# A change to a kernel

A Trainium2 kernel in raw Bass. Each change is traced through the code before it is run; then its result is given, and at the end why.

## The inputs

From the reference program:

~~~python
D_MODEL = 1024
BATCH = 1
SEQ = 512
DEPTH = 1
HEAD_DIM = 64
N_HEADS_NSA = 8
N_KV_NSA = 2
GROUP_NSA = N_HEADS_NSA // N_KV_NSA
N_HEADS_DIL = 8
ROPE_THETA = 500000.0
ROPE_DIM = HEAD_DIM // 4
CMP_BLOCK = 32
CMP_STRIDE = 16
CMP_HIDDEN = 256
SLC_BLOCK = 64
SLC_TOPK = 16
WIN_NSA = 512
DIL_CONFIGS = ((128, 1), (512, 4), (2048, 16))
BAND_BLOCK = 128
SLC_CHUNK = 64
N_EXPERTS = 32
TOP_K = 4
D_FF = D_MODEL
SWIGLU_LIMIT = 7.0
SWIGLU_ALPHA = 1.702
RMS_EPS = 1e-6
NEG_INF = -1e30
FORCE_SCORE = 1e9
Q_NSA = N_HEADS_NSA * HEAD_DIM
KV_NSA = N_KV_NSA * HEAD_DIM
Q_DIL = N_HEADS_DIL * HEAD_DIM
MIX_WIDTH = Q_NSA + Q_DIL
IN_WIDTHS = (Q_NSA, KV_NSA, KV_NSA, KV_NSA, KV_NSA, KV_NSA, KV_NSA, 3 * N_HEADS_NSA, Q_DIL, Q_DIL, Q_DIL)
IN_WIDTH = sum(IN_WIDTHS)
IN_SPLITS = tuple(int(s) for s in np.cumsum(IN_WIDTHS)[:-1])
SCALE = HEAD_DIM ** -0.5
kernel_name = "hybrid_nsa_dilated_moe_layer"
_drawn_inputs = setup_inputs
def setup_inputs(seed: int = 0) -> dict:
    key = jax.random.key(seed)
    ks = jax.random.split(key, 26)
    f32 = jnp.float32
    L = DEPTH
    def nrm(k, shape, scale):
        return jax.random.normal(k, shape, f32) * scale
    def gain(k, shape):
        return 1.0 + 0.05 * jax.random.normal(k, shape, f32)
    start = jax.random.randint(ks[2], (BATCH, 1), 0, 2048, jnp.int32)
    return {
        "x": nrm(ks[0], (BATCH, SEQ, D_MODEL), 1.0),
        "c": nrm(ks[1], (BATCH, D_MODEL), 1.0),
        "positions": start + jnp.arange(SEQ, dtype=jnp.int32)[None, :],
        "w_ada": nrm(ks[3], (L, D_MODEL, 6 * D_MODEL), D_MODEL ** -0.5),
        "b_ada": nrm(ks[4], (L, 6 * D_MODEL), 0.02),
        "g_pre_mix": gain(ks[5], (L, D_MODEL)),
        "g_post_mix": gain(ks[6], (L, D_MODEL)),
        "g_pre_ffn": gain(ks[7], (L, D_MODEL)),
        "g_post_ffn": gain(ks[8], (L, D_MODEL)),
        "w_in": nrm(ks[9], (L, D_MODEL, IN_WIDTH), D_MODEL ** -0.5),
        "cmp_pos": nrm(ks[10], (L, CMP_BLOCK, HEAD_DIM), 0.1),
        "w_cmp_k1": nrm(ks[11], (L, CMP_BLOCK * HEAD_DIM, CMP_HIDDEN), (CMP_BLOCK * HEAD_DIM) ** -0.5),
        "w_cmp_k2": nrm(ks[12], (L, CMP_HIDDEN, HEAD_DIM), CMP_HIDDEN ** -0.5),
        "w_cmp_v1": nrm(ks[13], (L, CMP_BLOCK * HEAD_DIM, CMP_HIDDEN), (CMP_BLOCK * HEAD_DIM) ** -0.5),
        "w_cmp_v2": nrm(ks[14], (L, CMP_HIDDEN, HEAD_DIM), CMP_HIDDEN ** -0.5),
        "g_out_nsa": gain(ks[15], (L, Q_NSA)),
        "g_out_dil": gain(ks[16], (L, Q_DIL)),
        "w_o": nrm(ks[17], (L, MIX_WIDTH, D_MODEL), MIX_WIDTH ** -0.5),
        "w_router": nrm(ks[18], (L, D_MODEL, N_EXPERTS), D_MODEL ** -0.5),
        "b_router": nrm(ks[19], (L, N_EXPERTS), 0.01),
        "w_up": nrm(ks[20], (L, N_EXPERTS, D_MODEL, 2 * D_FF), D_MODEL ** -0.5),
        "b_up": nrm(ks[21], (L, N_EXPERTS, 2 * D_FF), 0.02),
        "w_down": nrm(ks[22], (L, N_EXPERTS, D_FF, D_MODEL), D_FF ** -0.5),
        "b_down": nrm(ks[23], (L, N_EXPERTS, D_MODEL), 0.02),
    }
def setup_inputs(seed=0):
    import zlib
    import numpy as np
    out = dict(_drawn_inputs(seed))
    spreads = {}
    factors = {'b_up': 6.024, 'b_down': 8.0}
    for name, (base, spread) in spreads.items():
        noise = np.random.default_rng([zlib.crc32(name.encode()), seed]).standard_normal(out[name].shape)
        drawn = base * np.exp(spread * noise) if base else spread * noise
        out[name] = __import__('jax').numpy.asarray(drawn.astype(out[name].dtype))
    for name, factor in factors.items():
        out[name] = (out[name] * factor).astype(out[name].dtype)
    return out
~~~

## The kernel

This version passes the check below. Parts that the changes do not touch are left out, as marked.

~~~python
from contextlib import ExitStack
import numpy as np
import concourse.bass as bass
from concourse import mybir
ALU = mybir.AluOpType
ACT = mybir.ActivationFunctionType
AX = mybir.AxisListType
F32 = mybir.dt.float32
BF16 = mybir.dt.bfloat16
I32 = mybir.dt.int32
U32 = mybir.dt.uint32
P = 128
SEQ = 512
D = 1024
NT = SEQ // P
KT = D // P
HD = 64
# ... lines 18 to 22 left out
SLOTS = 64
LIMIT = 7.0
ALPHA = 1.702
N_SLC, N_WIN, N_DIL = 0, 1, 2
MAGIC = 12582912.0
PAD_ROW = 1024
C_ID, C_IOTA, C_TRI, C_MB, C_MULT, C_CM, C_CV, C_US = 0, 128, 256, 384, 896, 1408, 1536, 1664
C_INVF, C_SEL4, C_RT, C_HALF, C_PADH, C_NEGP, C_I32 = 1792, 1800, 1801, 1849, 1850, 1851, 1852
C_ALL = 1884
def shape_constants():
# ... lines 33 to 40 left out
        mult = (dist >= 0) * ((dist <= 128).astype(int) + (dist % 4 == 0) + (dist % 16 == 0))
# ... lines 42 to 55 left out
    half = p // SLOTS
# ... lines 57 to 61 left out
def hybrid_layer(nc, a, out):
# ... lines 63 to 74 left out
    with ExitStack() as ctx:
        W_ALL = 53200
        arena = ctx.enter_context(nc.sbuf_tensor("arena", [P, W_ALL], F32))
        ps = ctx.enter_context(nc.psum_tensor("ps", [P, 8, 512], F32))
        def sem(name):
            return ctx.enter_context(nc.semaphore(name))
        def take(at, *shape, parts=P, dt=F32):
            n = int(np.prod(shape))
            v = arena[0:parts, at:at + (n if dt in (F32, I32, U32) else n // 2)]
            if dt != F32:
                v = v.bitcast(dt)
            if len(shape) > 1:
                names = "abcd"[:len(shape)]
                v = v.rearrange(f"p ({' '.join(names)}) -> p {' '.join(names)}",
                                **{k: s for k, s in zip(names[1:], shape[1:])})
            return v
        def bc(ap, axis, n):
            v = ap.unsqueeze(axis)
            shape = list(v.shape)
            shape[axis] = n
            return v.broadcast_to(shape)
        A_AT, B_AT, D_AT, P_AT = [0, 16384], [8192, 24576], 32768, 40960
        upw = [[take(at[par], KT, 2, 512) for at in (A_AT, B_AT)] for par in range(2)]
        dnw = take(D_AT, 2, 2, 2, D)
        stage = [take(0, NT, 512), take(2048, NT, 512)]
        xn = take(0, NT, D)
        kdup = take(4096, NT, 6, 2, HD)
# ... lines 102 to 108 stand in the diff
        xs = take(36864, NT, D)
# ... lines 110 to 115 stand in the diff
        bias_b = take(26624, 3, 3 * D, parts=32, dt=BF16)
        cur = [P_AT]
        def put(*shape, parts=P, dt=F32):
            n = int(np.prod(shape))
            v = take(cur[0], *shape, parts=parts, dt=dt)
            cur[0] += n if dt in (F32, I32, U32) else (n + 1) // 2
            return v
        cf = put(C_ALL)
        ident = cf[:, C_ID:C_ID + P]
        identb, trib, usb, onesb = [put(P, dt=BF16) for _ in range(4)]
        mb_b = put(512, dt=BF16)
# ... lines 127 to 145 left out
        gate_all, row_all = put(68), put(68)
        xg_in = cf[:, C_MB:C_MB + 512]
        gate_c, idxs_c = put(1), put(1, dt=I32)
        assert cur[0] <= W_ALL, cur[0]
        cur[0] = small_end
# ... lines 151 to 158 stand in the diff
        cvec, ctmp = put(KT), put(3, KT)
# ... lines 160 to 170 stand in the diff
        mrow = pbuf[:, 2:4, :]
        rope_t = ptb[:, 0:2, :].rearrange("p a (b c) -> p (a b) c", c=256)
        silu_c = ptb[:, 2, 0:KT * 32].rearrange("p (j n) -> p j n", n=32)
        zero = pbuf[:, 3, :]
        diag = pbuf[:, 0, :].rearrange("p (a b) -> p a b", b=P)
# ... lines 176 to 179 left out
        maskb = take(17152, NT, 32, dt=BF16)
        cnt, nch = take(17216, 32), take(17248, 32)
        scan = [take(17280, 48), take(17344, 48)]
        flat_e = take(17408, NT, 32)
        prod = take(17664, 16, 32)
# ... lines 185 to 191 stand in the diff
        at_ring = {item: n for n, item in enumerate(RING)}
        IN_COLS = [(0, 512), (512, 1024), (1024, 1304), (1304, 1816), (1816, 2328), (2328, 2840)]
        def ring_view(n):
            kind, m = RING[n]
            v = ring[n % 2]
            if kind == "c1":
# ... lines 198 to 210 stand in the diff
        vt_ps, vt_sb, row_sb, modc_ps, modc_sb = [sem(n) for n in ("vt_ps", "vt_sb", "row_sb", "modc_ps", "modc_sb")]
        chain, achain, pchain = sem("dve_chain"), sem("act_chain"), sem("pool_chain")
        silu_e, silu_ready, trig_in, trig_ready = [sem(n) for n in ("silu_e", "silu_ready", "trig_in", "trig_ready")]
        sumsq, ms_ready, root_ready = [sem(n) for n in ("sumsq", "ms_ready", "root_ready")]
        xn_ready, tile_tr, ev_dve, ev_act = [sem(n) for n in ("xn_ready", "tile_tr", "ev_dve", "ev_act")]
        pj_ps, pj_ev, roped, tg_ps, tg_ev, ab_ready = [
            sem(n) for n in ("pj_ps", "pj_ev", "roped", "tg_ps", "tg_ev", "ab_ready")]
# ... lines 218 to 228 stand in the diff
        gx_in, gx_out = sem("gx_in"), sem("gx_out")
        a_in, b_in = [sem("a_in0"), sem("a_in1")], [sem("b_in0"), sem("b_in1")]
        d_in = [sem("d_in0"), sem("d_in1")]
        biasw_in = [sem("biasw_in0"), sem("biasw_in1")]
        sel_ready, sel_ps, idx_ready, gathered, moved, xg_tr, xgT_ready = [
            sem(n) for n in ("sel_ready", "sel_ps", "idx_ready", "gathered", "moved", "xg_tr", "xgT_ready")]
        up_a, up_b, glu_ready, sig_ready, act_ready, act_tr, actT_ready, dn_a, dn_b, y_ready, scattered, turn = [
            sem(n) for n in ("up_a", "up_b", "glu_ready", "sig_ready", "act_ready", "act_tr", "actT_ready", "dn_a", "dn_b",
                             "y_ready", "scattered", "pool_turn")]
        fin_in, fin_ready, out_done, tail_chain = [sem(n) for n in ("fin_in", "fin_ready", "out_done", "tail_chain")]
        PJ = {n: NT * n for n in range(6)}
        GROUPS = [("qraw", j) for j in range(4)] + [("qrot", j) for j in range(4)] + \
                 [("dup", j) for j in range(6)] + [("kwin", j) for j in range(2)] + \
# ... lines 242 to 249 stand in the diff
            sp.dma_start(cf[:, :], consts[:, :]).then_inc(consts_in, 16)
            sp.dma_start(cvec[:, :], c_d.rearrange("a (p j) -> (a p) j", j=KT)).then_inc(c_in, 16)
            vecs = [("b_ada", 48), ("g_pre_mix", 8), ("g_post_mix", 8), ("g_pre_ffn", 8), ("g_post_ffn", 8),
                    ("g_out_nsa", 4), ("g_out_dil", 4)]
            row = 0
            for name, n in vecs:
                sp.dma_start(vr[row:row + n, :], a[name].rearrange("l (r q) -> (l r) q", q=P)).then_inc(vec_in, 16)
                row += n
            sp.dma_start(cposr, a["cmp_pos"][0].rearrange("(m s) d -> m (s d)", s=2)).then_inc(vec_in, 16)
            for i in range(NT):
                sp.dma_start(xs[:, i, :], x_d[i * P:(i + 1) * P, :]).then_inc(x_in, 16)
                if i == 0:
                    sp.dma_start(posi[:, :], pos_d.rearrange("a (i p) -> p (a i)", p=P),
                                 allow_slow_non_contiguous=True).then_inc(pos_in, 16)
                    sp.dma_start(brow[:, :], a["b_router"].broadcast_to([P, 32])).then_inc(brow_in, 16)
# ... lines 265 to 271 stand in the diff
                    slot_used(n - 2)
                if kind == "ada":
                    src = w_ada[:, :, m * 512:(m + 1) * 512]
                elif kind == "in":
                    src = w_in[:, :, IN_COLS[m][0]:IN_COLS[m][1]]
                elif kind == "c1":
                    src = w_c1[m]
                else:
                    src = w_o[:, :, m * 512:(m + 1) * 512]
                sp.dma_start(ring_view(n), src).then_inc(ring_in[n % 2], 16)
# ... lines 282 to 287 left out
            def load_up(y, par, e, dst):
                src = w_up[y][:, bass.ds(e, 1)] if not isinstance(e, int) else w_up[y][:, e:e + 1]
# ... lines 290 to 292 left out
            def load_dn(y, e):
                src = w_dn[y][:, bass.ds(e, 1)] if not isinstance(e, int) else w_dn[y][:, e:e + 1]
                for h in range(2):
                    sp.dma_start(dnw[:, y, h], src[:, :, h].rearrange("p e q n -> p (e q) n")).then_inc(d_in[y], 16)
# ... lines 297 to 303 stand in the diff
            load_up(1, 0, 0, upw[0][1])
            for i in range(NT):
                sp.wait_ge(x2_ready, i + 1)
                sp.dma_start(x2_d[i * P:(i + 1) * P, :], xs[:, i, :]).then_inc(x2_out, 16)
            for i in range(NT):
                sp.wait_ge(xn_ready, NT + i + 1)
                sp.dma_start(xn2_d[2 * i * P:2 * (i + 1) * P, :].rearrange("(p h) n -> p (h n)", h=2), xn2[:, i, :])\
                  .then_inc(xn2_out, 16)
            sp.wait_ge(x2_out, 16 * NT)
# ... lines 313 to 353 left out
        def _(pool):
# ... lines 355 to 359 left out
            for dst, at, n in ((identb, C_ID, P), (trib, C_TRI, P), (usb, C_US, P), (mb_b, C_MB, 512), (cm_b, C_CM, P)):
                pool.tensor_copy(dst, cf[:, at:at + n]).then_inc(bconst, 1)
# ... lines 362 to 365 left out
                if part < 2:
                    pool.tensor_tensor(bias_f[:, :], bias_f[:, :], bias_b[:, part, :], ALU.subtract)\
                        .then_inc(bias_split, 1)
                    pool.wait_ge(bias_split, 2 * part + 2)
# ... lines 370 to 382 stand in the diff
                .then_inc(scattered, 16)
            pool.wait_ge(scattered, 16)
            pool.wait_ge(xn2_out, 16 * NT)
            def gather():
# ... lines 387 to 411 left out
        def _(act_e):
            links = [0]
            def link(ins):
                links[0] += 1
                ins.then_inc(achain, 1)
                act_e.wait_ge(achain, links[0])
# ... lines 418 to 423 stand in the diff
                act_e.wait_ge(sumsq, before + 1)
            act_e.wait_ge(c_in, 16)
            act_e.activation(ctmp[:, 0, :], cvec, ACT.Exp, scale=-1.0).then_inc(silu_e, 1)
# ... lines 427 to 433 left out
            def tile_evac(base, dst, ab):
                for kt in range(1, KT, 2):
                    act_e.wait_ge(tile_tr, base + kt + 1)
                    act_e.activation(dst[:, kt, :], ps[:, kt % 4, :], ACT.Identity, bias=ab[1][:, kt:kt + 1] if ab[1]
                                     is not None else 0.0, scale=ab[0][:, kt:kt + 1]).then_inc(ev_act, 1)
            act_e.wait_ge(ab_ready, 1)
            tile_evac(TILE_H, hT, (ab1[:, 0:8], ab1[:, 8:16]))
            def proj_evac(n):
                for i in range(NT):
# ... lines 443 to 458 left out
                    elif n == 2:
# ... lines 460 to 464 left out
                        act_e.activation(sg[:, i, :], b[:, 256:280], ACT.Exp, scale=-1.0).then_inc(pj_ev, 1)
                    else:
                        act_e.activation(v_dil[:, i, :], b, ACT.Copy).then_inc(pj_ev, 1)
# ... lines 468 to 470 left out
            act_e.activation(gel_u, ps[:, 0, 0:256], ACT.Copy).then_inc(gel_in, 1)
            act_e.wait_ge(gel_in, 2)
            act_e.activation(gel_e, gel_t, ACT.Exp, scale=-2.0 * float(np.sqrt(2.0 / np.pi))).then_inc(gel_out, 1)
# ... lines 474 to 512 stand in the diff
                act_e.activation(xn2[:, i, :], xs[:, i, :], ACT.Square, accum_out=st[:, 0, i:i + 1]).then_inc(sumsq, 1)
            root(NORM_H)
            act_e.wait_ge(ab_ready, 2)
            tile_evac(TILE_2, hT, (ab2[:, 0:8], ab2[:, 8:16]))
            act_e.wait_ge(gx_in, 1)
            act_e.activation(gk, gk, ACT.Exp).then_inc(gx_out, 1)
            def spread(turns):
                act_e.wait_ge(xg_tr, turns)
                for kt in range(KT):
                    src = ps[:, 2, (kt % 4) * P + (kt // 4) * SLOTS:(kt % 4) * P + (kt // 4) * SLOTS + SLOTS]
                    ins = act_e.activation(xgT[:, kt, :], src, ACT.Identity, bias=ab2[:, 8 + kt:9 + kt],
                                           scale=ab2[:, kt:kt + 1])
# ... lines 525 to 542 left out
        def _(v):
            links = [0]
            def link(ins):
                links[0] += 1
                ins.then_inc(chain, 1)
                v.wait_ge(chain, links[0])
            def rstd(norm, n, width):
                ss, ms, rt_, r, t = [st[:, row, 0:n] for row in range(5)]
                v.wait_ge(sumsq, SQ_BEFORE[norm + 1])
                if norm == NORM_Y:
                    link(v.tensor_tensor(ss, ss, st[:, 0, n:2 * n], ALU.add))
                v.tensor_scalar(ms, ss, 1.0 / width, EPS, ALU.mult, ALU.add).then_inc(ms_ready, 1)
                v.wait_ge(root_ready, norm + 1)
                link(v.reciprocal(r, rt_))
                link(v.tensor_tensor(t, r, r, ALU.mult))
                link(v.tensor_tensor(t, t, ms, ALU.mult))
                link(v.tensor_scalar(t, t, -0.5, 1.5, ALU.mult, ALU.add))
                link(v.tensor_tensor(r, r, t, ALU.mult))
# ... lines 561 to 609 left out
            def tile_evac(base, dst, ab):
                for kt in range(0, KT, 2):
                    v.wait_ge(tile_tr, base + kt + 1)
                    v.tensor_scalar(dst[:, kt, :], ps[:, kt % 4, :], ab[0][:, kt:kt + 1],
                                    ab[1][:, kt:kt + 1] if ab[1] is not None else None, ALU.mult,
                                    ALU.add if ab[1] is not None else ALU.bypass).then_inc(ev_dve, 1)
# ... lines 616 to 628 left out
            def group_evac(g):
                kind, j = GROUPS[g]
                v.wait_ge(tg_ps, g + 1)
                b = ps[:, 4 + g % 4, :]
                if kind in ("qraw", "qrot", "qdil"):
                    dst = {"qraw": qraw, "qrot": qrot, "qdil": qdil}[kind][:, j, :]
# ... lines 635 to 640 left out
                else:
                    dst = kslc[:, j - 4, :] if kind == "dup" else kwin[:, j, :] if kind == "kwin" else kdil[:, j, :]
# ... lines 643 to 669 left out
            for q in range(4):
                src = bass.AP(kc.tensor, kc.offset + q * SEQ, [[kc.ap[0][0], P], [2, 16], [16, 31]])
# ... lines 672 to 684 left out
            for g in range(2):
                src = bc(hps[:, :, 64 + 32 * g:96 + 32 * g], 2, 4)
# ... lines 687 to 696 left out
            v.tensor_tensor(p_view, s_view, bc(m32, 2, 32), ALU.add).then_inc(sc_in, 1)
            v.wait_ge(sc_exp, 1)
            link(v.tensor_reduce(l32, p_view, AX.X, ALU.add))
            link(v.reciprocal(l32, l32))
            sg4 = sg.rearrange("p i (h t) -> p i h t", t=3)
            link(v.tensor_tensor(sc8[:, 2], sc8[:, 1], sg4[:, :, :, 0], ALU.mult))
            link(v.tensor_tensor(p_view, p_view, bc(g32, 2, 32), ALU.mult))
            valid = cf[:, C_CV:C_CV + P].rearrange("p (i c) -> p i c", c=32)
            v.tensor_tensor(p_cmp.rearrange("p i (h c) -> p i h c", c=32), p_cmp.rearrange("p i (h c) -> p i h c", c=32),
# ... lines 706 to 714 stand in the diff
            v.wait_ge(modc_sb, 2)
            link(v.scalar_tensor_tensor(out=ab2[:, 0:8], in0=modc[:, 32:40], scalar=1.0, in1=vt[:, 64:72],
                                        op0=ALU.add, op1=ALU.mult))
# ... lines 718 to 778 stand in the diff
                    if n:
                        v.wait_ge(diag_ps, n)
                    for q in range(4):
                        kt = 4 * half + q
                        ins = v.tensor_scalar(diag[:, q, :], ident, modc[:, col + kt:col + kt + 1], None, ALU.mult)
                    ins.then_inc(diag_ready, 1)
                    v.wait_ge(diag_ps, n + 1)
# ... lines 786 to 798 stand in the diff
            for i in range(NT):
                v.tensor_scalar(xn2[:, i, :], xs[:, i, :], st[:, 3, i:i + 1], None, ALU.mult).then_inc(xn_ready, 1)
            tile_evac(TILE_2, hT, (ab2[:, 0:8], ab2[:, 8:16]))
            v.wait_ge(logit_ps, 1)
            link(v.tensor_tensor(lg, ps[:, 4, 0:P].rearrange("p (i e) -> p i e", e=32), bc(brow, 1, NT), ALU.add))
# ... lines 804 to 826 left out
            for s in range(5):
                src, dst = scan[s % 2], scan[(s + 1) % 2]
# ... lines 829 to 934 left out
        def _(pe):
# ... lines 936 to 940 left out
            def arrived(item):
                n = at_ring[item]
                pe.wait_ge(ring_in[n % 2], 16 * (n // 2 + 1))
                return ring_view(n)
# ... lines 945 to 964 left out
            def turn_tiles(base, src, ready, count):
                for kt in range(KT):
                    if kt >= 4:
                        pe.wait_ge((ev_dve, ev_act)[kt % 2], (base + kt - 4) // 2 + 1)
                    for i in range(NT):
                        if kt == 0:
                            pe.wait_ge(ready, count(i))
                        ins = pe.transpose(ps[:, kt % 4, i * P:(i + 1) * P], src[:, i, kt * P:(kt + 1) * P], ident)
                    ins.then_inc(tile_tr, 1)
# ... lines 974 to 987 left out
            def turn_group(g):
                kind, j = GROUPS[g]
                if g >= 4:
                    pe.wait_ge(tg_ev, g - 3)
                for i in range(NT):
                    if kind == "dup":
                        src = kdup[:, i, j].rearrange("p u d -> p (u d)")
                    else:
                        buf = stage[{"qraw": 0, "qrot": 0, "kwin": 1, "qdil": 0, "kdil": 1}[kind]]
                        src = buf[:, i, j * P:(j + 1) * P]
# ... lines 998 to 1053 left out
            for odd in range(2):
                for pair in range(4):
                    h = 2 * pair + odd
                    off = HD * odd
                    for i in range(NT):
                        at = (i % 2) * 256 + h * 32
                        ins = pe.matmul(ps[:, 4 + i // 2, at:at + 32], qraw[off:off + HD, pair, i * P:(i + 1) * P],
                                        kcT[off:off + HD, h // 4, :], start=False, stop=(odd == 1 and pair == 3),
                                        skip_group_check=True)
                if odd == 0:
                    ins.then_inc(row_turn, 1)
                    pe.wait_ge(row_turn, 1)
            ins.then_inc(sc_ps, 1)
            pe.wait_ge(pc_ready, 1)
            for g in range(2):
                for i in range(NT):
# ... lines 1070 to 1106 stand in the diff
                    pe.wait_ge(pt_dve, u + 1)
# ... lines 1108 to 1163 stand in the diff
                    ins = pe.matmul(ps[:, 4, 32 * i:32 * (i + 1)], hT[:, kt, i * P:(i + 1) * P], wr[:, kt, :],
                                    start=(kt == 0), stop=(kt == KT - 1))
            ins.then_inc(logit_ps, 1)
            pe.wait_ge(mask_ready, 1)
# ... lines 1168 to 1190 left out
            with pe.Fori(0, N_EXP // 2) as e2:
                for par in range(2):
# ... lines 1193 to 1195 left out
                    with pe.Fori(0, chunks) as j:
# ... lines 1197 to 1202 left out
                        for y in range(2):
                            pe.wait_ge((a_in, b_in)[y][par], weights_here * 2)
                            for h in range(2):
                                col = 1024 * h + 512 * y
# ... lines 1207 to 1251 left out
~~~

## The check

Each version is built for the chip and then run in the instruction-level simulator with its race detector on. The run must end, and the outputs must be finite and agree with the reference within bounds. A version can fail by a data race, a semaphore race, a deadlock, NaN or inf, wrong values, a read of memory that it has not written, or a refusal by the build. The simulator fills memory that was never written with NaN and refuses most reads of bytes that still belong to an earlier tile.

## Change 1, to the kernel above

~~~diff
--- before.py
+++ after.py
@@ -102,7 +102,7 @@
         ring = [take(8192, 4096), take(12288, 4096)]
         qraw, qrot, qdil, kdil = [take(16384 + 2048 * n, 4, SEQ) for n in range(4)]
         kslc, kwin = take(24576, 2, SEQ), take(25600, 2, SEQ)
-        o_all = take(26624, NT, D)
+        yrows = take(26624, NT, D)
         kc = take(26624, 4, SEQ)
         blk = take(30720, 16, 4, 32)
         hT = take(32768, KT, SEQ)
@@ -110,6 +110,9 @@
         gel_u, gel_t, gel_e = take(0, 256), take(256, 256), take(512, 256)
         hidT, hidv = take(768, 2, P), take(1024, 2, 2, 4, 32)
         p_cmp = take(2048, NT, 256)
+        osq = take(4096, KT, SEQ)
+        probs = take(26624, 4, 2, SEQ)
+        oT = hT
         pcT = take(3072, 2, NT, P)
         w2k, w2v = take(7168, 2, 2, HD), take(7424, 2, HD)
         bias_f = take(4096, 3 * D, parts=32)
@@ -151,8 +154,7 @@
         v_slc, v_win, v_dil = put(NT, P), put(NT, P), put(NT, 512)
         pbuf = put(4, 512)
         ptb = put(3, 512)
-        negm, lsum, osc = put(96), put(24, 4), put(2, 2, 4)
-        otmp = put(2, 4, HD)
+        negm, lsum, scl = put(96), put(96), put(4, 2)
         sg = put(NT, 24)
         vt, modc, posT = put(88), put(48), put(16)
         ab1 = put(16)
@@ -160,11 +162,12 @@
         posi, posf = put(NT, dt=I32), put(NT)
         ang, trig, rk = put(NT, 8), put(2, NT, 8), put(2, NT, 8)
         brow = put(32)
-        st = put(6, 8)
+        st, orstd = put(6, 8), put(8)
         kcT, vc4 = put(2, 32), put(2, HD)
         sc8 = put(3, 4, 8)
         wr, ones_f = put(KT, 32), put(P)
         assert cur[0] <= W_ALL - 1, cur[0]
+        pT = pbuf.rearrange("p (s h) k -> p s h k", h=2)
         gbm = ptb[:, 0:2, :].rearrange("p a b -> p (a b)")
         vr = pbuf[0:88, 0, 0:P]
         cposr = pbuf[0:16, 1, 0:P]
@@ -185,7 +188,7 @@
         gk, gres = take(18176, NT, TOP_K), take(18192, NT, TOP_K)
         gsum = take(18208, NT)
         ghi = take(18216, 3, 16, dt=BF16)
-        xn2 = o_all
+        xn2 = yrows
         yfin, x2fin = take(0, NT, D), take(4096, NT, D)
         RING = [("ada", n) for n in range(4)] + [("in", n) for n in range(6)] + [("c1", 0), ("c1", 1)] + \
                [("ada", n) for n in range(4, 12)] + [("wo", 0), ("wo", 1)]
@@ -198,13 +201,16 @@
                 return v.rearrange("p (m n) -> p m n", n=256)
             w = IN_COLS[m][1] - IN_COLS[m][0] if kind == "in" else 512
             return v[:, 0:KT * w].rearrange("p (k n) -> p k n", n=w)
-        heads = [(ty, h) for ty in range(3) for h in range(8)]
-        UNITS = 4 * len(heads)
-        DIL_U = 4 * 16
+        units = [(ty, pr, i) for pr in range(4) for ty in (N_SLC, N_WIN) for i in range(NT)] + \
+                [(N_DIL, pr, i) for pr in range(4, 8) for i in range(NT)]
+        UNITS, DIL_U = len(units), 32
+        def pair_end(pr):
+            return 8 * (pr + 1) if pr < 4 else DIL_U + 4 * (pr - 3)
+        pair_last = {pair_end(pr) - 1: pr for pr in range(8)}
         consts_in, x_in, vec_in, c_in, pos_in, brow_in, w2_in, bias_in, wr_in = [
             sem(n) for n in ("consts_in", "x_in", "vec_in", "c_in", "pos_in", "brow_in", "w2_in", "bias_in", "wr_in")]
         ring_in = [sem("ring_in0"), sem("ring_in1")]
-        ada_ps, o_scaled, gb_sb, routed = [sem(n) for n in ("ada_ps", "o_scaled", "gb_sb", "routed")]
+        ada_ps, gb_sb, routed = [sem(n) for n in ("ada_ps", "gb_sb", "routed")]
         row_turn = sem("row_turn")
         bconst, zeroed, bias_split, bias_out = [
             sem(n) for n in ("bconst", "zeroed", "bias_split", "bias_out")]
@@ -218,11 +224,12 @@
         gate_e, blk_ready, blk_zero, hid_u, gel_in, gel_out, hid_ready, hid_tr, hid_sb, cv_ps, cv_sb = [
             sem(n) for n in ("gate_e", "blk_ready", "blk_zero", "hid_u", "gel_in", "gel_out", "hid_ready", "hid_tr",
                              "hid_sb", "cv_ps", "cv_sb")]
-        sc_ps, sc_in, sc_exp, pc_ready, pc_tr, pc_sb, oc_ps, oc_sb = [
-            sem(n) for n in ("sc_ps", "sc_in", "sc_exp", "pc_ready", "pc_tr", "pc_sb", "oc_ps", "oc_sb")]
-        qk_done, neg_ready, exp_done, mul_done, tr_done, pt_dve, pt_act, pv_done, o_ev, o_add = [
-            sem(n) for n in ("qk_done", "neg_ready", "exp_done", "mul_done", "tr_done", "pt_dve", "pt_act", "pv_done",
-                             "o_ev", "o_add")]
+        sc_ps, sc_in, sc_exp, pc_ready, pc_tr, pc_sb = [
+            sem(n) for n in ("sc_ps", "sc_in", "sc_exp", "pc_ready", "pc_tr", "pc_sb")]
+        qk_done, neg_ready, exp_done, scl_ready, scaled_act, scaled_pool, tr_done, pt_dve, pt_act, pv_done, o_ev, o_sq = [
+            sem(n) for n in ("qk_done", "neg_ready", "exp_done", "scl_ready", "scaled_act", "scaled_pool", "tr_done",
+                             "pt_dve", "pt_act", "pv_done", "o_ev", "o_sq")]
+        osum_ps, orstd_ready, y_nsa, y_sum = [sem(n) for n in ("osum_ps", "orstd_ready", "y_nsa", "y_sum")]
         diag_ready, diag_ps, wo_ps, x2_ready, x2_out, xn2_out, logit_ps, mask_ready, count_ps, ctab_ready = [
             sem(n) for n in ("diag_ready", "diag_ps", "wo_ps", "x2_ready", "x2_out", "xn2_out", "logit_ps",
                              "mask_ready", "count_ps", "ctab_ready")]
@@ -242,8 +249,8 @@
                  [("qdil", j) for j in range(4)] + [("kdil", j) for j in range(4)]
         at_group = {g: n for n, g in enumerate(GROUPS)}
         NORM_X, NORM_O, NORM_Y, NORM_H, NORM_F = range(5)
-        SQ_BEFORE = [0, 4, 12, 20, 24]
-        TILE_H, TILE_Y, TILE_2 = 0, 8, 16
+        SQ_BEFORE = [0, 4, 4, 12, 16]
+        TILE_H, TILE_2 = 0, 8
         block = ctx.enter_context(nc.Block())
         @block.sync
         def _(sp):
@@ -265,7 +272,7 @@
             def slot_used(n):
                 kind, m = RING[n]
                 done, count = {"ada": (ada_ps, m + 1), "in": (pj_ps, NT * (m + 1)), "c1": (hid_u, 1),
-                               "wo": (wo_ps, NT * (m + 1))}[kind]
+                               "wo": (wo_ps, 2 * NT * (m + 1))}[kind]
                 sp.wait_ge(done, count)
             for n, (kind, m) in enumerate(RING):
                 if n >= 2:
@@ -297,7 +304,7 @@
             def load_bias(par, e):
                 src = bias_d[bass.ds(e, 1)] if not isinstance(e, int) else bias_d[e:e + 1]
                 sp.dma_start(biasw[:, par, :], src.rearrange("e s n -> (e s) n")).then_inc(biasw_in[par], 16)
-            sp.wait_ge(oc_sb, 4)
+            sp.wait_ge(osum_ps, 1)
             load_up(0, 0, 0, upw[0][0])
             slot_used(len(RING) - 2)
             slot_used(len(RING) - 1)
@@ -370,13 +377,14 @@
             pool.dma_start(bias_d, bias_b).then_inc(bias_out, 16)
             pool.wait_ge(bias_out, 16)
             pool.memset(blk[:, :, :, 31:32], 0.0).then_inc(blk_zero, 1)
-            for hd in range(16):
-                ty, h = heads[hd]
-                pool.wait_ge(o_ev, hd + 1)
-                dst = o_all[:, :, h * HD:(h + 1) * HD]
-                pool.tensor_tensor(dst, dst, otmp[:, hd % 2], ALU.add).then_inc(o_add, 1)
-                pool.wait_ge(o_add, hd + 1)
-            pool.wait_ge(o_scaled, 8)
+            for u, (ty, pr, i) in enumerate(units):
+                w = P * (i + 1)
+                pool.wait_ge(scl_ready, u + 1)
+                for h in (range(2) if ty == N_DIL else (1,)):
+                    pb = probs[:, u % 4, h, 0:w]
+                    ins = pool.tensor_scalar(pb, pb, scl[:, u % 4, h:h + 1], None, ALU.mult)
+                ins.then_inc(scaled_pool, 1)
+            pool.wait_ge(pv_done, UNITS)
             pool.memset(zero, 0.0).then_inc(zeroed, 1)
             pool.wait_ge(zeroed, 1)
             pool.dma_start(moe_d.rearrange("(r p) n -> p r n", p=P), bc(zero, 1, (2 * SEQ + 2 * P) // P))\
@@ -418,6 +426,8 @@
             def root(norm):
                 act_e.wait_ge(ms_ready, norm + 1)
                 act_e.activation(st[:, 2, :], st[:, 1, :], ACT.Sqrt).then_inc(root_ready, 1)
+                if norm == NORM_O:
+                    act_e.wait_ge(orstd_ready, 1)
             junk = pbuf[:, 1, :]
             def square(src, col, before):
                 act_e.activation(junk, src, ACT.Square, accum_out=st[:, 0, col:col + 1]).then_inc(sumsq, 1)
@@ -474,39 +484,54 @@
             act_e.wait_ge(sc_in, 1)
             act_e.activation(p_cmp, p_cmp, ACT.Exp).then_inc(sc_exp, 1)
             def exps(u):
-                i = u % 4
+                ty, pr, i = units[u]
                 w = P * (i + 1)
                 act_e.wait_ge(neg_ready, u + 1)
                 if u >= 4:
                     act_e.wait_ge(tr_done, u - 3)
-                if u < DIL_U:
-                    act_e.activation(pbuf[:, u % 4, 0:w], ps[:, u % 4, 0:w], ACT.Exp, bias=negm[:, u:u + 1],
-                                     accum_out=lsum[:, u // 4, i:i + 1]).then_inc(exp_done, 1)
-                else:
-                    act_e.activation(pbuf[:, u % 4, 0:w], ps[:, u % 4, 0:w], ACT.Exp, bias=negm[:, u:u + 1])\
-                        .then_inc(exp_done, 1)
+                for h in range(2):
+                    n = 2 * u + h
+                    ins = act_e.activation(probs[:, u % 4, h, 0:w], ps[:, u % 2 * 2 + h, 0:w], ACT.Exp,
+                                           bias=negm[:, n:n + 1],
+                                           accum_out=lsum[:, n:n + 1] if ty != N_DIL else None)
+                ins.then_inc(exp_done, 1)
+            def scale_first(u):
+                ty, pr, i = units[u]
+                if ty != N_DIL:
+                    act_e.wait_ge(scl_ready, u + 1)
+                    pb = probs[:, u % 4, 0, 0:P * (i + 1)]
+                    act_e.activation(pb, pb, ACT.Copy, scale=scl[:, u % 4, 0:1]).then_inc(scaled_act, 1)
+            def pair_squares(pr):
+                act_e.wait_ge(o_ev, pr + 1)
+                act_e.activation(osq[:, pr, :], ps[:, 6 + pr % 2, :], ACT.Square).then_inc(o_sq, 1)
             exps(0)
             exps(1)
-            for u in range(UNITS):
+            scale_first(0)
+            exps(2)
+            scale_first(1)
+            for u, (ty, pr, i) in enumerate(units):
+                if u + 3 < UNITS:
+                    exps(u + 3)
                 if u + 2 < UNITS:
-                    exps(u + 2)
-                if u >= DIL_U:
-                    w = P * (u % 4 + 1)
+                    scale_first(u + 2)
+                if ty == N_DIL:
+                    w = P * (i + 1)
                     act_e.wait_ge(tr_done, u + 1)
-                    act_e.wait_ge(pv_done, u - 2)
-                    act_e.activation(ptb[:, u % 3, 0:w], ps[:, 4 + u % 2, 0:w], ACT.Copy).then_inc(pt_act, 1)
-            act_e.wait_ge(o_ev, len(heads))
-            act_e.wait_ge(o_add, 16)
-            act_e.wait_ge(tr_done, UNITS)
-            for half in range(2):
+                    act_e.wait_ge(pv_done, u - 1)
+                    act_e.activation(pT[:, u % 2, :, 0:w], ps[:, 4:6, 0:w], ACT.Copy).then_inc(pt_act, 1)
+                if u - 2 in pair_last:
+                    pair_squares(pair_last[u - 2])
+            pair_squares(7)
+            root(NORM_O)
+            for n in range(2):
                 for i in range(NT):
-                    square(o_all[:, i, half * 512:(half + 1) * 512], half * 4 + i, SQ_BEFORE[NORM_O] + half * 4 + i)
-            root(NORM_O)
-            tile_evac(TILE_Y, hT, (vt[:, 80:88], None))
-            for i in range(NT):
-                act_e.wait_ge(wo_ps, NT + i + 1)
-                for m in range(2):
-                    square(ps[:, 2 * i + m, :], 4 * m + i, SQ_BEFORE[NORM_Y] + 2 * i + m)
+                    act_e.wait_ge(wo_ps, 8 * n + i + 1)
+                    act_e.activation(yrows[:, i, 512 * n:512 * (n + 1)], ps[:, i, :], ACT.Copy, scale=orstd[:, i:i + 1])\
+                        .then_inc(y_nsa, 1)
+            for n in range(2):
+                for i in range(NT):
+                    act_e.wait_ge(y_sum, 4 * n + i + 1)
+                    square(yrows[:, i, 512 * n:512 * (n + 1)], 4 * n + i, SQ_BEFORE[NORM_Y] + 4 * n + i)
             root(NORM_Y)
             for i in range(NT):
                 act_e.wait_ge(x2_ready, i + 1)
@@ -706,9 +731,6 @@
                             bc(valid, 2, 8), ALU.mult).then_inc(pc_ready, 1)
             v.wait_ge(pc_tr, 1)
             v.tensor_copy(pcT, ps[:, 6:8, :].rearrange("p g (i q) -> p g i q", i=NT)).then_inc(pc_sb, 1)
-            for i in range(NT):
-                v.wait_ge(oc_ps, 1)
-                v.tensor_copy(o_all[:, i, 0:512], ps[:, i, :]).then_inc(oc_sb, 1)
             for n in range(4, 12):
                 ada_rows(n)
             ada_cols(4, 12)
@@ -718,61 +740,6 @@
             v.tensor_copy(ab2[:, 8:16], modc[:, 24:32]).then_inc(ab_ready, 1)
             link(v.tensor_tensor(modc[:, 16:24], modc[:, 16:24], vt[:, 56:64], ALU.mult))
             link(v.tensor_tensor(modc[:, 40:48], modc[:, 40:48], vt[:, 72:80], ALU.mult))
-            def row_max(u):
-                w = P * (u % 4 + 1)
-                v.wait_ge(qk_done, u + 1)
-                v.tensor_reduce(negm[:, u:u + 1], ps[:, u % 4, 0:w], AX.X, ALU.max, negate=True).then_inc(neg_ready, 1)
-            def weigh(u):
-                i = u % 4
-                w = P * (i + 1)
-                v.wait_ge(exp_done, u + 1)
-                pb = pbuf[:, u % 4, 0:w]
-                v.tensor_tensor_reduce(pb, pb, cf[:, C_MULT + (3 - i) * P:C_MULT + 512], 1.0, 0.0, ALU.mult, ALU.add,
-                                       lsum[:, u // 4, i:i + 1]).then_inc(mul_done, 1)
-            def pt_evac(u):
-                w = P * (u % 4 + 1)
-                v.wait_ge(tr_done, u + 1)
-                if u >= 3:
-                    v.wait_ge(pv_done, u - 2)
-                v.tensor_copy(ptb[:, u % 3, 0:w], ps[:, 4 + u % 2, 0:w]).then_inc(pt_dve, 1)
-            def o_evac(hd):
-                ty, h = heads[hd]
-                v.wait_ge(pv_done, 4 * hd + 4)
-                if hd < 16:
-                    v.wait_ge(exp_done, 4 * hd + 4)
-                else:
-                    v.wait_ge(mul_done, 4 * (hd - 16) + 4)
-                r = osc[:, 0, hd % 2, :]
-                link(v.reciprocal(r, lsum[:, hd, :]))
-                src = ps[:, 6 + hd % 2, 0:256].rearrange("p (i d) -> p i d", d=HD)
-                if ty == N_DIL:
-                    v.tensor_tensor(o_all[:, :, 512 + h * HD:512 + (h + 1) * HD], src, bc(r, 2, HD), ALU.mult)\
-                        .then_inc(o_ev, 1)
-                    return
-                s = osc[:, 1, hd % 2, :]
-                link(v.tensor_tensor(s, r, sg4[:, :, h, ty + 1], ALU.mult))
-                if hd >= 2:
-                    v.wait_ge(o_add, hd - 1)
-                v.tensor_tensor(otmp[:, hd % 2], src, bc(s, 2, HD), ALU.mult).then_inc(o_ev, 1)
-            for u in range(3):
-                row_max(u)
-            for u in range(UNITS):
-                if u + 3 < UNITS:
-                    row_max(u + 3)
-                if u >= DIL_U:
-                    weigh(u)
-                else:
-                    pt_evac(u)
-                if u % 4 == 1 and u > 4:
-                    o_evac(u // 4 - 1)
-            o_evac(len(heads) - 1)
-            rstd(NORM_O, 8, 512)
-            for half in range(2):
-                for i in range(NT):
-                    o = o_all[:, i, half * 512:(half + 1) * 512]
-                    v.tensor_scalar(o, o, st[:, 3, half * 4 + i:half * 4 + i + 1], None, ALU.mult)\
-                        .then_inc(o_scaled, 1)
-            tile_evac(TILE_Y, hT, (vt[:, 80:88], None))
             for m, col in enumerate((16, 40)):
                 for half in range(2):
                     n = 2 * m + half
@@ -786,13 +753,77 @@
                     dst = (gbm, gbf)[m][:, half * 512:(half + 1) * 512]
                     v.tensor_copy(dst, ps[:, 4, :]).then_inc(gb_sb, 1)
                     v.wait_ge(gb_sb, n + 1)
+            def row_max(u):
+                w = P * (units[u][2] + 1)
+                b = u % 2 * 2
+                v.wait_ge(qk_done, u + 1)
+                v.tensor_reduce(negm[:, 2 * u:2 * u + 2], ps[:, b:b + 2, 0:w], AX.X, ALU.max, negate=True)\
+                    .then_inc(neg_ready, 1)
+            def sums(u):
+                ty, pr, i = units[u]
+                v.wait_ge(exp_done, u + 1)
+                ls = lsum[:, 2 * u:2 * u + 2]
+                if ty == N_DIL:
+                    for h in range(2):
+                        pb = probs[:, u % 4, h, 0:P * (i + 1)]
+                        ins = v.tensor_tensor_reduce(pb, pb, cf[:, C_MULT + (3 - i) * P:C_MULT + 512], 1.0, 0.0,
+                                                     ALU.mult, ALU.add, lsum[:, 2 * u + h:2 * u + h + 1])
+                    link(ins)
+                if u >= 4:
+                    v.wait_ge(scaled_pool, u - 3)
+                    if u < DIL_U + 4:
+                        v.wait_ge(scaled_act, u - 3)
+                dst = scl[:, u % 4, :]
+                if ty == N_DIL:
+                    v.reciprocal(dst, ls).then_inc(scl_ready, 1)
+                else:
+                    link(v.reciprocal(dst, ls))
+                    v.tensor_tensor(dst, dst, sg4[:, i, 2 * pr:2 * pr + 2, ty + 1], ALU.mult).then_inc(scl_ready, 1)
+            def pt_evac(u):
+                ty, pr, i = units[u]
+                if ty == N_DIL:
+                    return
+                w = P * (i + 1)
+                v.wait_ge(tr_done, u + 1)
+                if u >= 2:
+                    v.wait_ge(pv_done, u - 1)
+                v.tensor_copy(pT[:, u % 2, :, 0:w], ps[:, 4:6, 0:w]).then_inc(pt_dve, 1)
+            def pair_out(pr):
+                v.wait_ge(pv_done, pair_end(pr))
+                v.tensor_scalar(oT[:, pr, :], ps[:, 6 + pr % 2, :], vt[:, 80 + pr:81 + pr], None, ALU.mult)\
+                    .then_inc(o_ev, 1)
+            row_max(0)
+            row_max(1)
+            sums(0)
+            row_max(2)
+            sums(1)
+            for u in range(UNITS):
+                pt_evac(u)
+                if u + 3 < UNITS:
+                    row_max(u + 3)
+                if u + 2 < UNITS:
+                    sums(u + 2)
+                if u - 2 in pair_last:
+                    pair_out(pair_last[u - 2])
+            pair_out(7)
+            v.wait_ge(osum_ps, 1)
+            link(v.tensor_copy(st[:, 0, :], ps[:, 7, 0:8]))
+            rstd(NORM_O, 8, 512)
+            v.tensor_copy(orstd, st[:, 3, :]).then_inc(orstd_ready, 1)
+            v.wait_ge(orstd_ready, 1)
+            for n in range(2):
+                for i in range(NT):
+                    v.wait_ge(wo_ps, 8 * n + 4 + i + 1)
+                    v.wait_ge(y_nsa, 4 * n + i + 1)
+                    y = yrows[:, i, 512 * n:512 * (n + 1)]
+                    v.scalar_tensor_tensor(out=y, in0=ps[:, 4 + i, :], scalar=orstd[:, 4 + i:5 + i], in1=y,
+                                           op0=ALU.mult, op1=ALU.add).then_inc(y_sum, 1)
             rstd(NORM_Y, 4, D)
-            v.wait_ge(wo_ps, 2 * NT)
-            for i in range(NT):
-                y = o_all[:, i, :]
-                link(v.scalar_tensor_tensor(out=y.rearrange("p (m n) -> p m n", m=2), in0=ps[:, 2 * i:2 * i + 2, :],
-                                            scalar=st[:, 3, i:i + 1], in1=gbm.rearrange("p (m n) -> p m n", m=2),
-                                            op0=ALU.mult, op1=ALU.mult))
+            v.wait_ge(y_sum, 2 * NT)
+            for i in range(NT):
+                y = yrows[:, i, :]
+                link(v.scalar_tensor_tensor(out=y, in0=y, scalar=st[:, 3, i:i + 1], in1=gbm, op0=ALU.mult,
+                                            op1=ALU.mult))
                 v.tensor_tensor(xs[:, i, :], xs[:, i, :], y, ALU.add).then_inc(x2_ready, 1)
             v.wait_ge(x2_ready, NT)
             rstd(NORM_H, 4, D)
@@ -1070,37 +1101,35 @@
                     ins = pe.transpose(ps[:, 6 + g, i * P:(i + 1) * P], p_cmp[:, i, g * P:(g + 1) * P], ident)
             ins.then_inc(pc_tr, 1)
             pe.wait_ge(pc_sb, 1)
-            for r in range(4):
-                for g in range(2):
-                    for i in range(NT):
-                        h = 4 * g + r
-                        ins = pe.matmul(ps[:, i, h * HD:(h + 1) * HD], pcT[32 * r:32 * r + 32, g, i, :],
-                                        vc4[32 * r:32 * r + 32, g, :], start=True, stop=True)
-                if r < 3:
-                    ins.then_inc(row_turn, 1)
-                    pe.wait_ge(row_turn, r + 2)
-            ins.then_inc(oc_ps, 1)
             for n in range(4, 12):
                 ada(n)
                 if n > 4:
                     ada_t(n - 1)
             ada_t(11)
             pe.wait_ge(modc_sb, 2)
-            pe.wait_ge(oc_sb, 4)
+            for m in range(2):
+                for half in range(2):
+                    pe.wait_ge(diag_ready, 2 * m + half + 1)
+                    for q in range(4):
+                        ins = pe.matmul(ps[:, 4, q * P:(q + 1) * P], ones_f, diag[:, q, :], start=True, stop=True)
+                    ins.then_inc(diag_ps, 1)
+            pe.wait_ge(gb_sb, 4)
             def qk(u):
-                ty, h = heads[u // 4]
-                i = u % 4
+                ty, pr, i = units[u]
                 w = P * (i + 1)
-                if u >= 4:
-                    pe.wait_ge(exp_done, u - 3)
-                off = HD * (h % 2)
-                q = (qdil if ty == N_DIL else qrot)[off:off + HD, h // 2, i * P:(i + 1) * P]
-                k = (kslc[off:off + HD, h // 4], kwin[off:off + HD, h // 4], kdil[off:off + HD, h // 2])[ty][:, 0:w]
-                pe.matmul(ps[:, u % 4, 0:w], q, k, start=True, stop=False)
-                if ty == N_DIL:
-                    ins = pe.matmul(ps[:, u % 4, 0:w], identb, mb_b[:, (3 - i) * P:512], start=False, stop=True)
-                else:
-                    ins = pe.matmul(ps[:, u % 4, i * P:w], identb, trib, start=False, stop=True)
+                if u >= 2:
+                    pe.wait_ge(exp_done, u - 1)
+                b = u % 2 * 2
+                for h in range(2):
+                    rows = slice(HD * h, HD * h + HD)
+                    q = (qdil[rows, pr - 4] if ty == N_DIL else qrot[rows, pr])[:, i * P:(i + 1) * P]
+                    k = (kdil[rows, pr - 4] if ty == N_DIL else (kslc, kwin)[ty][rows, pr // 2])[:, 0:w]
+                    pe.matmul(ps[:, b + h, 0:w], q, k, start=True, stop=False)
+                for h in range(2):
+                    if ty == N_DIL:
+                        ins = pe.matmul(ps[:, b + h, 0:w], identb, mb_b[:, (3 - i) * P:512], start=False, stop=True)
+                    else:
+                        ins = pe.matmul(ps[:, b + h, i * P:w], identb, trib, start=False, stop=True)
                 ins.then_inc(qk_done, 1)
             def copied(u):
                 if u < DIL_U:
@@ -1108,56 +1137,77 @@
                 else:
                     pe.wait_ge(pt_act, u - DIL_U + 1)
             def turn(u):
+                pe.wait_ge(scaled_pool, u + 1)
                 if u < DIL_U:
-                    pe.wait_ge(exp_done, u + 1)
-                else:
-                    pe.wait_ge(mul_done, u - DIL_U + 1)
-                if u >= 2:
-                    copied(u - 2)
-                for kb in range(u % 4 + 1):
-                    ins = pe.transpose(ps[:, 4 + u % 2, kb * P:(kb + 1) * P], pbuf[:, u % 4, kb * P:(kb + 1) * P], ident)
+                    pe.wait_ge(scaled_act, u + 1)
+                if u >= 1:
+                    copied(u - 1)
+                for h in range(2):
+                    for kb in range(units[u][2] + 1):
+                        cols = slice(kb * P, (kb + 1) * P)
+                        ins = pe.transpose(ps[:, 4 + h, cols], probs[:, u % 4, h, cols], ident)
                 ins.then_inc(tr_done, 1)
+            turns = [1]
             def pv(u):
-                ty, h = heads[u // 4]
-                hd, i = u // 4, u % 4
+                ty, pr, i = units[u]
+                bank = 6 + pr % 2
                 copied(u)
-                if i == 0 and hd >= 2:
-                    pe.wait_ge(o_ev, hd - 1)
-                val, col = ((v_slc, h // 4 * HD), (v_win, h // 4 * HD), (v_dil, h * HD))[ty]
+                if (u == 0 or u - 1 in pair_last) and pr >= 2:
+                    pe.wait_ge(o_ev, pr - 1)
+                    pe.wait_ge(o_sq, pr - 1)
+                if ty == N_SLC and i == 0:
+                    for h in range(2):
+                        r = 32 * (pr % 2 * 2 + h)
+                        ins = pe.matmul(ps[64 * h:64 * h + 64, bank, :], vc4[r:r + 32, pr // 2, :],
+                                        pcT[r:r + 32, pr // 2].rearrange("p i q -> p (i q)"), start=True, stop=False,
+                                        skip_group_check=True)
+                        ins.then_inc(row_turn, 1)
+                        turns[0] += 1
+                        pe.wait_ge(row_turn, turns[0])
                 for kb in range(i + 1):
-                    ins = pe.matmul(ps[:, 6 + hd % 2, i * HD:(i + 1) * HD], ptb[:, u % 3, kb * P:(kb + 1) * P],
-                                    val[:, kb, col:col + HD], start=(kb == 0), stop=(kb == i))
+                    for h in range(2):
+                        hd = 2 * pr + h
+                        val = v_dil[:, kb, (hd - 8) * HD:(hd - 7) * HD] if ty == N_DIL else \
+                            (v_slc, v_win)[ty][:, kb, pr // 2 * HD:(pr // 2 + 1) * HD]
+                        ins = pe.matmul(ps[64 * h:64 * h + 64, bank, i * P:(i + 1) * P], val,
+                                        pT[:, u % 2, h, kb * P:(kb + 1) * P], start=(ty == N_DIL and kb == 0),
+                                        stop=(ty != N_SLC and kb == i), skip_group_check=True)
                 ins.then_inc(pv_done, 1)
-            for u in range(3):
+            for u in range(2):
                 qk(u)
+            qk(2)
             for u in range(UNITS):
-                if u + 3 < UNITS:
-                    qk(u + 3)
                 turn(u)
                 if u:
                     pv(u - 1)
+                if u + 3 < UNITS:
+                    qk(u + 3)
             pv(UNITS - 1)
-            turn_tiles(TILE_Y, o_all, o_scaled, lambda i: 8)
-            for m in range(2):
-                for half in range(2):
-                    pe.wait_ge(diag_ready, 2 * m + half + 1)
-                    for q in range(4):
-                        ins = pe.matmul(ps[:, 4, q * P:(q + 1) * P], ones_f, diag[:, q, :], start=True, stop=True)
-                    ins.then_inc(diag_ps, 1)
-            pe.wait_ge(gb_sb, 4)
+            pe.wait_ge(o_sq, 8)
+            pe.wait_ge(o_ev, 8)
+            for grp in range(2):
+                for i in range(NT):
+                    for j in range(4):
+                        ins = pe.matmul(ps[:, 7, grp * 4 + i:grp * 4 + i + 1], osq[:, grp * 4 + j, i * P:(i + 1) * P],
+                                        ones_f[:, 0:1], start=(j == 0), stop=(j == 3))
+            ins.then_inc(osum_ps, 1)
+            for n in range(2):
+                w = arrived(("wo", n))
+                for grp in range(2):
+                    for i in range(NT):
+                        if n:
+                            pe.wait_ge((y_nsa, y_sum)[grp], i + 1)
+                        elif grp and i == 3:
+                            pe.wait_ge(orstd_ready, 1)
+                        for j in range(4):
+                            kt = grp * 4 + j
+                            ins = pe.matmul(ps[:, 4 * grp + i, :], oT[:, kt, i * P:(i + 1) * P], w[:, kt, :],
+                                            start=(j == 0), stop=(j == 3))
+                        ins.then_inc(wo_ps, 1)
+            pe.wait_ge(x2_ready, NT)
+            turn_tiles(TILE_2, xn2, xn_ready, lambda i: NT + i + 1)
             pe.wait_ge(ev_dve, 8)
             pe.wait_ge(ev_act, 8)
-            for n in range(2):
-                w = arrived(("wo", n))
-                for i in range(NT):
-                    for kt in range(KT):
-                        ins = pe.matmul(ps[:, 2 * i + n, :], hT[:, kt, i * P:(i + 1) * P], w[:, kt, :],
-                                        start=(kt == 0), stop=(kt == KT - 1))
-                    ins.then_inc(wo_ps, 1)
-            pe.wait_ge(x2_ready, NT)
-            turn_tiles(TILE_2, xn2, xn_ready, lambda i: NT + i + 1)
-            pe.wait_ge(ev_dve, 12)
-            pe.wait_ge(ev_act, 12)
             pe.wait_ge(wr_in, 16)
             for i in range(NT):
                 for kt in range(KT):
~~~

### Trace

1. Hunks in order.
 - Buffers: `o_all` becomes `yrows` (26624..30720). New are `osq` (4096..8192), `probs` (26624..30720), `oT = hT` (32768..36864), `pT` over `pbuf`, `scl` and `orstd`. `otmp` and `osc` go.
 - `units` replaces `heads`. Semaphores and `SQ_BEFORE` are renumbered, and TILE_Y is dropped.
 - SP: wo slot counts double, and the first weight load waits on `osum_ps`.
 - Pool: scales probabilities.
 - ACT: two-head exps, scaling, squares, and yrows from banks 0-3.
 - DVE: the `oc` copy goes, the diag block moves before attention, and the attention loop and output norm are new.
 - PE: diag moves, qk/turn/pv use head pairs, compressed output accumulates in banks 6/7, and w_o runs in two groups.

2. Sizes. `units` has 4*2*4 + 4*4 = 48 entries, so 2u+h ends at 95, inside `negm` and `lsum` of 96. `pair_end` gives 8, 16, 24, 32, 36, 40, 44, 48. The puts shrink from 720 to 200 words, plus 8 for `orstd`, so space does not grow.

3. Does `probs` hit live bytes? `kc` and `bias_b` start at 26624. The first write is `exps(0)` after `neg_ready` 1, which DVE issues behind its reads of `kc`. The pool waits `bias_out` before raising `blk_zero`. The consumer of `blk_zero` is left out, but `blk` must be complete before the scores that DVE has already processed. `yrows` overwrites `probs` only after `wo_ps` 1, behind every transpose on PE.

4. Does `osq` hit `pcT`? `pcT` is 3072..4096 and `osq` starts at 4096. `bias_f`, `kdup` and `w2k` in that range are finished before the scores. `load_up(0, 0, 0, ...)` overwrites 0..8192 after `osum_ps` 1. That increment sits behind the last `osq` read and the last `pcT` read (pair 3, unit 24).

5. Diag moved early. `diag` is `pbuf[:, 0]`. PE reads it, then DVE waits `diag_ps`, so `pT` slot 0 is written later. `gbm` is `ptb[:, 0:2]`, which attention no longer writes. `silu_c` is in `ptb[:, 2]`. The definition of `gbf` is left out. It must outlive the experts, but its address cannot be checked here.

6. QK banks. Unit u uses banks 2(u%2) and the next. `qk(u)` waits `exp_done` u-1, so unit u-2 is exponentiated. Heads 0 and 1 use row groups 0 and 64 in different banks, so those concurrent writes do not share a bank. `kslc[rows, pr // 2]` equals the old h//4.

7. Sums and scaling. For unit 0, exps fills `lsum[0:2]`, `sums(0)` waits `exp_done` 1, and ACT scales head 0 while the pool scales head 1. `turn(0)` waits both. `scl` slot reuse at u=4 waits 1 and 1. At u=35 it waits `scaled_act` 32, the exact total; at u=36 that wait is dropped. In `turn`, dilated units wait only the pool, which scales both heads. The two ACT or Pool instructions share one increment; ACT is strict FIFO and each Q7 is strict FIFO as the Trainium skill's TensorE page states, so the last completion covers both on every core.

8. Transposes. Banks 4 and 5 are single-buffered, and `turn(u)` waits `copied(u - 1)`. `pT` slot u%2 waits `pv_done` u-1, so pv(u-2) is finished. `copied` switches from `pt_dve` 32 to `pt_act` 1 at u=32.

9. Does the reordered pipeline lock? First trip: PE does qk0, qk1, then qk2 after exp 0. ACT `exps(2)` needs `row_max(2)`, after `sums(0)`, which needs only exp 0. Then turn(0) precedes qk(3), which needs `exp_done` 2. Middle dilated trip u=40: ACT exps(43) needs row_max(43), then qk(43), then pv(39), then `pt_act` 8, issued in ACT trip 39. At u=9, `pair_out(0)` needs `pv_done` 8, issued in PE trip 8. At u=33 pair 3 leaves, and PE needs `o_ev` 4 only in pv(36). At the end pair 6 leaves at u=45 and pair 7 after the loop. No cycle appears.

10. Accumulation in banks 6/7. The compressed matmul uses `start=True` across all 512 columns, for partitions 0-63 and then 64-127. By the Trainium skill's PSUM page a start clears only written quadrants, so head 1 leaves head 0's bits. Slc and win units all use `start=False`, adding onto that. A dilated start at i=1 clears bits of columns 0-127, but data remain and nothing more is added there. Row index 32*(pr%2*2+h) equals head%4.

11. Different row tiles into one bank: each compressed matmul increments `row_turn` and PE waits it. The counter was 1 after the scores, and `turns = [1]` continues at 2, so r=0 and r=32 do not overlap, nor does the K=128 pv that follows.

12. Bank 6/7 readers: DVE `pair_out` increments `o_ev`, ACT waits `o_ev` pr+1 before its square, and PE waits both pr-1 counts before reusing the bank. DVE and ACT therefore never read it together.

13. Output norm. The sums go to bank 7 columns 0-7 after `o_sq` 8 and `o_ev` 8. DVE copies them to `st`. `rstd(NORM_O)` waits `sumsq` 4, already met, and `root` waits `ms_ready` 2. PE writes bank 7 again at grp 1, i=3, behind `orstd_ready`. NORM_Y waits 12 = 4+8, and NORM_H 16.

14. W_o. ACT waits `wo_ps` 8n+i+1 and DVE 8n+5+i, matching the issue order. At n=1 PE waits `y_nsa` or `y_sum` i+1, so each bank was read. Applying gain `vt[:, 80 + pr]` first and the per-token factor afterwards is algebraically the same. DVE's instruction has one PSUM tensor input. `slot_used` waits 8 and 16, the new totals.

15. TILE_2 = 8: `tile_tr` stands at 8 after TILE_H. At kt=4 PE waits `ev_dve` 5, the first new one, and the final 8s match. `oT` is overwritten only behind all w_o reads through `x2_ready`. The pool's `zero` in `pbuf[:, 3]` waits `pv_done` 48; `junk` is row 1, used after w_o.

16. Operand legality. The pool's `tensor_scalar` touches SBUF only. `ACT.Copy` with a `[P,1]` scale is new; scale as a per-partition pointer is what the Trainium skill's ScalarE page allows, and it does not say Copy is excluded. Matmul starts at 0/32/64/96 and N=512 fit one bank.

17. Weighing: no printed line yields a certain fault. The riskiest new access is the compressed start in banks 6/7 under a later accumulation, closed by the `row_turn` wait and the `o_ev`/`o_sq` waits. Remaining doubt lies in the unseen `gbf` placement and Copy with a pointer scale. The forecast is a pass.

Verdict before the run: it passes the check (chance of passing: 77 in 100).

### Result

The version passed the check.

## Why change 1 passed

A near version failed with a data race:

~~~text
PsumBankConflict: PSUM bank conflict (core 0): Activation READ(ps) and the earlier DVE READ(ps) both use PSUM bank 6, partitions 0-31, and nothing orders them: the earlier instruction is DVE instruction #208 and engine Activation is only synchronized with DVE instructions through #207.
[cut]
~~~

From that version to this one:

~~~diff
--- before.py
+++ after.py
@@ -503,5 +503,5 @@
                     act_e.activation(pb, pb, ACT.Copy, scale=scl[:, u % 4, 0:1]).then_inc(scaled_act, 1)
             def pair_squares(pr):
-                act_e.wait_ge(pv_done, pair_end(pr))
+                act_e.wait_ge(o_ev, pr + 1)
                 act_e.activation(osq[:, pr, :], ps[:, 6 + pr % 2, :], ACT.Square).then_inc(o_sq, 1)
             exps(0)
~~~

The easiest place to break is the hand-off of banks 6 and 7, where two engines read the same finished pair. DVE's `pair_out` reads `ps[:, 6 + pr % 2, :]` after `v.wait_ge(pv_done, pair_end(pr))` and raises `o_ev`. ACT's `pair_squares` reads the same bank.

In the near version ACT waited on the same `pv_done` count, so both reads became ready together. Its message names an Activation read and DVE instruction #208, also a read, on bank 6, partitions 0-31, with ACT synchronized only through #207. The DVE instruction is likely `pair_out` of an even pair; the message does not give the pair. The passing line `act_e.wait_ge(o_ev, pr + 1)` makes ACT wait for that DVE read to complete, and through it for the `pv_done` count too.

The rule, in the message and in the Trainium skill's PSUM page alike, is that two engines must not touch one bank and quadrant at once, reads against reads included. PE's waits on `o_ev` and `o_sq` at `pr - 1` then guard reuse of the bank, and `row_turn` separates the compressed matmuls of different row tiles.

The trace in hindsight. Step 12 decided it: it quotes `o_ev` pr+1 as what keeps DVE and ACT apart, the very line the near version lacks. Steps 10 and 11 close the bank-wide start and the row tiles, and their counts hold.

One statement is false. Step 10 says "Row index 32*(pr%2*2+h) equals head%4"; with head = 2*pr + h it equals 32*(head%4), so head 3 gives 96, not 3. The conclusion stands.

Steps 3 and 4 rested partly on left-out lines for `blk_zero` and the last uses of `kdup` and `w2k`. Step 5 left `gbf` open. The run settles these, and Copy with a pointer scale from step 16, for the simulator only; the chip is not run.

To carry over. When a change lets two engines read the same finished PSUM bank and quadrant, check that one is ordered after the other's read, for example by a wait on a semaphore the other raises at its read, since a shared wait on the producer orders neither. Then check that the producer waits for both before reusing the bank.
